# Retention-to-RWKV handover: new scratch layout for the chunk-pair buffers, rotary sum and gated retention output moved from GpSimd to VectorE

A Trainium2 kernel in raw Bass, reviewed for correctness before it was run.

## The reference

~~~python
import jax
import jax.numpy as jnp
from jax import lax
import numpy as np
D_MODEL = 2048
BATCH = 1
SEQ = 256
DEPTH = 1
CHUNK = 64
NORM_EPS = 1e-6
RET_HEADS = 4
RET_DK = 256
RET_DV = 256
RET_QK = RET_HEADS * RET_DK
RET_WIDTH = RET_HEADS * RET_DV
ROPE_BASE = 10000.0
RWKV_HEAD = 64
RWKV_WIDTH = D_MODEL // 2
RWKV_HEADS = RWKV_WIDTH // RWKV_HEAD
DECAY_LORA = 64
AAA_LORA = 64
GATE_LORA = 128
RWKV_COLS = 3 * RWKV_WIDTH + DECAY_LORA + AAA_LORA + GATE_LORA
RWKV_GN_EPS = 64e-5
IN_COLS = 2 * RET_QK + 2 * RET_WIDTH + RWKV_COLS + 2 * D_MODEL
PEER_HEADS = 8
PEER_NKEYS = 128
PEER_NEXPERTS = PEER_NKEYS * PEER_NKEYS
PEER_DQ = 256
PEER_TOPK = 16
PEER_BLOCK = 128
kernel_name = 'hybrid_retention_rwkv7_peer_block'
def _split(z, sizes):
    idx = [int(s) for s in np.cumsum(sizes)[:-1]]
    return jnp.split(z, idx, axis=-1)
def rms_norm(x, w):
    xf = x.astype(jnp.float32)
    y = xf * lax.rsqrt(jnp.mean(xf * xf, axis=-1, keepdims=True) + NORM_EPS)
    return (y * w.astype(jnp.float32)).astype(x.dtype)
def head_norm(z, w, b, eps):
    h, d = z.shape[-2], z.shape[-1]
    zf = z.astype(jnp.float32)
    mu = jnp.mean(zf, axis=-1, keepdims=True)
    var = jnp.mean(jnp.square(zf - mu), axis=-1, keepdims=True)
    y = (zf - mu) * lax.rsqrt(var + eps)
    y = y * w.reshape(h, d).astype(jnp.float32) + b.reshape(h, d).astype(jnp.float32)
    return y.astype(z.dtype)
def rotary(z, pos):
    d = z.shape[-1]
    half = d // 2
    inv_freq = ROPE_BASE ** (-jnp.arange(half, dtype=jnp.float32) * 2.0 / d)
    ang = pos.astype(jnp.float32)[:, None] * inv_freq[None, :]
    cos = jnp.cos(ang)[None, :, None, :]
    sin = jnp.sin(ang)[None, :, None, :]
    zf = z.astype(jnp.float32)
    z1, z2 = zf[..., :half], zf[..., half:]
    return jnp.concatenate([z1 * cos - z2 * sin, z2 * cos + z1 * sin], axis=-1).astype(z.dtype)
def retention_chunkwise(q, k, v):
    b, t, h, dk = q.shape
    nc = t // CHUNK
    log_g = jnp.log(1.0 - jnp.exp2(-5.0 - jnp.arange(h, dtype=jnp.float32)))
    n = jnp.arange(CHUNK, dtype=jnp.float32)
    d_intra = jnp.exp(log_g[:, None, None] * jnp.abs(n[:, None] - n[None, :]))
    q_decay = jnp.exp(log_g[:, None] * (n[None, :] + 1.0))
    k_decay = jnp.exp(log_g[:, None] * (CHUNK - 1.0 - n[None, :]))
    chunk_decay = jnp.exp(log_g * CHUNK)
    def to_chunks(z):
        return z.reshape(b, nc, CHUNK, h, z.shape[-1]).transpose(0, 3, 1, 2, 4)
    qc, kc, vc = to_chunks(q), to_chunks(k), to_chunks(v)
    scores = jnp.einsum('bhcnd,bhcmd->bhcnm', qc, kc) * d_intra[None, :, None].astype(q.dtype)
    o_intra = jnp.einsum('bhcnm,bhcme->bhcne', scores, vc)
    kv = jnp.einsum('bhcmd,bhcme->bhcde', kc * k_decay[None, :, None, :, None].astype(k.dtype), vc)
    kv = jnp.moveaxis(kv, 2, 0).astype(jnp.float32)
    def step(s, kv_c):
        return s * chunk_decay[None, :, None, None] + kv_c, s
    s0 = jnp.zeros((b, h, dk, vc.shape[-1]), jnp.float32)
    _, s_prev = lax.scan(step, s0, kv)
    o_inter = jnp.einsum('bhcnd,cbhde->bhcne', qc * q_decay[None, :, None, :, None].astype(q.dtype),
                         s_prev.astype(q.dtype))
    o = o_intra + o_inter
    return o.transpose(0, 2, 3, 1, 4).reshape(b, t, h, vc.shape[-1])
def rwkv7_time_mix(z, mix, w0, w_up, a0, a_up, g_up, k_k, k_a, r_k, ln_w, ln_b):
    b, t, _ = z.shape
    z_prev = jnp.pad(z, ((0, 0), (1, 0), (0, 0)))[:, :-1]
    z = z + (z_prev - z) * mix
    r, k, v, xw, xa, xg = _split(z, [RWKV_WIDTH, RWKV_WIDTH, RWKV_WIDTH, DECAY_LORA, AAA_LORA, GATE_LORA])
    w = -jax.nn.softplus(-(w0 + jnp.tanh(xw) @ w_up)) - 0.5
    a = jax.nn.sigmoid(a0 + xa @ a_up)
    g = jax.nn.sigmoid(xg) @ g_up
    def heads(u):
        return u.reshape(b, t, RWKV_HEADS, RWKV_HEAD)
    kk = heads(k * k_k)
    kkf = kk.astype(jnp.float32)
    kk = (kkf / jnp.maximum(jnp.sqrt(jnp.sum(kkf * kkf, axis=-1, keepdims=True)), 1e-12)).astype(k.dtype)
    k = k * (1.0 + (a - 1.0) * k_a)
    r, k, v, a = heads(r), heads(k), heads(v), heads(a)
    decay = jnp.exp(-jnp.exp(heads(w).astype(jnp.float32)))
    def step(s, inp):
        r_t, w_t, k_t, v_t, kk_t, a_t = inp
        sa = jnp.einsum('bhij,bhj->bhi', s, -kk_t)
        s = s * w_t[:, :, None, :] + sa[..., None] * (kk_t * a_t)[:, :, None, :] + v_t[..., None] * k_t[:, :, None, :]
        return s, jnp.einsum('bhij,bhj->bhi', s, r_t)
    xs = tuple(jnp.moveaxis(u, 1, 0).astype(jnp.float32) for u in (r, decay, k, v, kk, a))
    s0 = jnp.zeros((b, RWKV_HEADS, RWKV_HEAD, RWKV_HEAD), jnp.float32)
    _, y = lax.scan(step, s0, xs)
    y = jnp.moveaxis(y, 0, 1).astype(z.dtype)
    y = head_norm(y, ln_w, ln_b, RWKV_GN_EPS)
    y = y + jnp.sum(r * k * r_k, axis=-1, keepdims=True) * v
    return y.reshape(b, t, RWKV_WIDTH) * g
def peer(u, w_q, keys_1, keys_2, expert_u, expert_v):
    b, t, d = u.shape
    tok = u.reshape(b * t, d)
    ntok = b * t
    q = (tok @ w_q).reshape(ntok, PEER_HEADS, 2, PEER_DQ // 2)
    s1 = jnp.einsum('nhd,kd->nhk', q[:, :, 0], keys_1).astype(jnp.float32)
    s2 = jnp.einsum('nhd,kd->nhk', q[:, :, 1], keys_2).astype(jnp.float32)
    v1, i1 = lax.top_k(s1, PEER_TOPK)
    v2, i2 = lax.top_k(s2, PEER_TOPK)
    cand = (v1[..., :, None] + v2[..., None, :]).reshape(ntok, PEER_HEADS, PEER_TOPK * PEER_TOPK)
    top, idx = lax.top_k(cand, PEER_TOPK)
    e1 = jnp.take_along_axis(i1, idx // PEER_TOPK, axis=-1)
    e2 = jnp.take_along_axis(i2, idx % PEER_TOPK, axis=-1)
    experts = e1 * PEER_NKEYS + e2
    gates = jax.nn.softmax(top, axis=-1).astype(u.dtype)
    nb = ntok // PEER_BLOCK
    def block(args):
        xb, eb, gb = args
        ue = jnp.take(expert_u, eb, axis=0)
        act = jax.nn.gelu(jnp.einsum('nhkd,nd->nhk', ue, xb), approximate=False) * gb
        return jnp.einsum('nhk,nhkd->nd', act, jnp.take(expert_v, eb, axis=0))
    out = lax.map(block, (tok.reshape(nb, PEER_BLOCK, d),
                          experts.reshape(nb, PEER_BLOCK, PEER_HEADS, PEER_TOPK),
                          gates.reshape(nb, PEER_BLOCK, PEER_HEADS, PEER_TOPK)))
    return out.reshape(b, t, d)
def setup_inputs(seed: int = 0) -> dict:
    key = jax.random.key(seed)
    ks = jax.random.split(key, 32)
    f32 = jnp.float32
    L = DEPTH
    def nrm(k, shape, scale):
        return jax.random.normal(k, shape, f32) * scale
    return {
        'x': nrm(ks[0], (BATCH, SEQ, D_MODEL), 1.0),
        'norm1_w': 1.0 + nrm(ks[1], (L, D_MODEL), 0.02),
        'w_in': nrm(ks[2], (L, D_MODEL, IN_COLS), D_MODEL ** -0.5),
        'ret_gn_w': 1.0 + nrm(ks[3], (L, RET_WIDTH), 0.02),
        'ret_gn_b': nrm(ks[4], (L, RET_WIDTH), 0.02),
        'rwkv_mix': jax.random.uniform(ks[5], (L, RWKV_COLS), f32),
        'rwkv_w0': jax.random.uniform(ks[6], (L, RWKV_WIDTH), f32, -6.0, -1.0),
        'rwkv_w_up': nrm(ks[7], (L, DECAY_LORA, RWKV_WIDTH), 0.5 * DECAY_LORA ** -0.5),
        'rwkv_a0': nrm(ks[8], (L, RWKV_WIDTH), 0.1),
        'rwkv_a_up': nrm(ks[9], (L, AAA_LORA, RWKV_WIDTH), 0.5 * AAA_LORA ** -0.5),
        'rwkv_g_up': nrm(ks[10], (L, GATE_LORA, RWKV_WIDTH), GATE_LORA ** -0.5),
        'rwkv_k_k': 0.85 + nrm(ks[11], (L, RWKV_WIDTH), 0.02),
        'rwkv_k_a': 1.0 + nrm(ks[12], (L, RWKV_WIDTH), 0.02),
        'rwkv_r_k': nrm(ks[13], (L, RWKV_HEADS, RWKV_HEAD), 0.1),
        'rwkv_ln_w': 1.0 + nrm(ks[14], (L, RWKV_WIDTH), 0.02),
        'rwkv_ln_b': nrm(ks[15], (L, RWKV_WIDTH), 0.02),
        'w_ret_branch': nrm(ks[16], (L, RET_WIDTH, D_MODEL), RET_WIDTH ** -0.5),
        'w_rwkv_branch': nrm(ks[17], (L, RWKV_WIDTH, D_MODEL), RWKV_WIDTH ** -0.5),
        'w_out': nrm(ks[18], (L, D_MODEL, D_MODEL), D_MODEL ** -0.5),
        'norm2_w': 1.0 + nrm(ks[19], (L, D_MODEL), 0.02),
        'peer_w_q': nrm(ks[20], (L, D_MODEL, PEER_HEADS * PEER_DQ), D_MODEL ** -0.5),
        'peer_keys_1': nrm(ks[21], (L, PEER_NKEYS, PEER_DQ // 2), (PEER_DQ // 2) ** -0.5),
        'peer_keys_2': nrm(ks[22], (L, PEER_NKEYS, PEER_DQ // 2), (PEER_DQ // 2) ** -0.5),
        'peer_u': nrm(ks[23], (L, PEER_NEXPERTS, D_MODEL), D_MODEL ** -0.5),
        'peer_v': nrm(ks[24], (L, PEER_NEXPERTS, D_MODEL), 0.5),
        'final_norm_w': 1.0 + nrm(ks[25], (D_MODEL,), 0.02),
    }
def reference(x, norm1_w, w_in, ret_gn_w, ret_gn_b, rwkv_mix, rwkv_w0, rwkv_w_up, rwkv_a0,
              rwkv_a_up, rwkv_g_up, rwkv_k_k, rwkv_k_a, rwkv_r_k, rwkv_ln_w, rwkv_ln_b,
              w_ret_branch, w_rwkv_branch, w_out, norm2_w, peer_w_q, peer_keys_1, peer_keys_2,
              peer_u, peer_v, final_norm_w):
    b, t, _ = x.shape
    pos = jnp.arange(t, dtype=jnp.int32)
    for layer in range(DEPTH):
        h = rms_norm(x, norm1_w[layer])
        z = h @ w_in[layer]
        q, k, v, g_ret_out, z_rwkv, gate_ret, gate_rwkv = _split(
            z, [RET_QK, RET_QK, RET_WIDTH, RET_WIDTH, RWKV_COLS, D_MODEL, D_MODEL])
        q = rotary(q.reshape(b, t, RET_HEADS, RET_DK), pos)
        k = rotary(k.reshape(b, t, RET_HEADS, RET_DK), pos) * (RET_DK ** -0.5)
        o_ret = retention_chunkwise(q, k, v.reshape(b, t, RET_HEADS, RET_DV))
        o_ret = head_norm(o_ret, ret_gn_w[layer], ret_gn_b[layer], NORM_EPS).reshape(b, t, RET_WIDTH)
        o_ret = o_ret * jax.nn.silu(g_ret_out)
        o_rwkv = rwkv7_time_mix(z_rwkv, rwkv_mix[layer], rwkv_w0[layer], rwkv_w_up[layer], rwkv_a0[layer],
                                rwkv_a_up[layer], rwkv_g_up[layer], rwkv_k_k[layer], rwkv_k_a[layer],
                                rwkv_r_k[layer], rwkv_ln_w[layer], rwkv_ln_b[layer])
        merged = (jax.nn.sigmoid(gate_ret) * (o_ret @ w_ret_branch[layer])
                  + jax.nn.sigmoid(gate_rwkv) * (o_rwkv @ w_rwkv_branch[layer]))
        x = x + merged @ w_out[layer]
        h2 = rms_norm(x, norm2_w[layer])
        x = x + peer(h2, peer_w_q[layer], peer_keys_1[layer], peer_keys_2[layer], peer_u[layer], peer_v[layer])
    return rms_norm(x, final_norm_w)
_drawn_inputs = setup_inputs
def setup_inputs(seed=0):
    import zlib
    import numpy as np
    out = dict(_drawn_inputs(seed))
    spreads = {}
    factors = {'ret_gn_w': 23.422,
     'ret_gn_b': 23.303,
     'rwkv_w_up': 2.842,
     'rwkv_k_k': 39.667,
     'rwkv_k_a': 3.047,
     'rwkv_ln_w': 26.243,
     'rwkv_ln_b': 24.122,
     'final_norm_w': 20.214,
     'norm2_w': 7.912}
    for name, (base, spread) in spreads.items():
        noise = np.random.default_rng([zlib.crc32(name.encode()), seed]).standard_normal(out[name].shape)
        drawn = base * np.exp(spread * noise) if base else spread * noise
        out[name] = jnp.asarray(drawn.astype(out[name].dtype))
    for name, factor in factors.items():
        out[name] = (out[name] * factor).astype(out[name].dtype)
    return out
~~~

## The kernel before

This version passed the check below.

Parts that the change does not touch are left out, as marked.

~~~python
import numpy as np
import concourse.bass as bass
from concourse import mybir
from contextlib import ExitStack
P = 128
TOK = 256
DM = 2048
KC = DM // P
HEADS = 4
NE = 16384
BLOCKS = NE // P
TOPK = 16
NORM_EPS = 1e-6
GN_EPS = 64e-5
IDENT, IOTA, S1MASK, BDMASK, LEVEL, ONES, COS, SIN = 0, 128, 256, 512, 640, 1408, 1536, 1792
NCONST = 2048
VEC_ROWS = [("norm1_w", 16), ("rwkv_mix", 26), ("ret_gn_w", 8), ("ret_gn_b", 8), ("rwkv_w0", 8), ("rwkv_a0", 8),
            ("rwkv_k_k", 8), ("rwkv_k_a", 8), ("rwkv_r_k", 8), ("rwkv_ln_w", 8), ("rwkv_ln_b", 8)]
VEC = {}
_at = 0
for _name, _rows in VEC_ROWS:
    VEC[_name] = (_at, _rows)
    _at += _rows
VROWS = _at
VEC["norm2_w"] = (VROWS, 16)
NVEC = VROWS + 16
SEG = {"main_rwkv": (0, 0, 13, 4, 0), "main_ret": (52, 13, 16, 4, 0), "gates": (116, 29, 16, 4, 0), "ret": (180, 45, 8, 2, 0), "rwkv": (196, 53, 8, 2, 8),
       "out": (212, 61, 8, 4, 0), "wq": (244, 69, 8, 4, 0)}
U0, V0 = 276, 532
PEEL = {"main_ret": 8, "gates": 4}
PREP_MIX, PREP_LORA_IN, PREP_LORA_W, PREP_DECAY, PREP_EXP, PREP_LORA_A, PREP_A = 3, 12, 14, 16, 20, 21, 23
PREP_SCAN, PREP_KN, PREP_SHIFT, PREP_ROOT = 23, 28, 29, 31
HEAD_SQUARE, HEAD_VAR_MM, HEAD_VAR, HEAD_BONUS_MM, HEAD_ROOT, HEAD_BONUS, HEAD_REST, HEAD_GATE_MM = 2, 4, 6, 9, 9, 11, 13, 15
EXP_AT, PICKED_AT, GATE_AT = 13, 16, 48
GATE_PARTS = ((0, 96), (96, 128))
GATE_BASE = (0, 32)
GATE_STEPS = (4, 8)
V_TURN = 3
# ... lines 39 to 54 left out
def hybrid_block_kernel(nc, a):
    f32, f32r, u32 = mybir.dt.float32, mybir.dt.float32r, mybir.dt.uint32
    ALU, ACT, AX = mybir.AluOpType, mybir.ActivationFunctionType, mybir.AxisListType
    ds = bass.ds
    ctx = ExitStack()
    with ctx:
        def sb(name, shape, dt=f32):
            return ctx.enter_context(nc.sbuf_tensor(name, shape, dt))
        class Sems(dict):
            def __missing__(self, name):
                self[name] = ctx.enter_context(nc.semaphore("s_" + name))
                return self[name]
        S = Sems()
# ... lines 68 to 70 left out
        raw = sb("raw", [P, 4, 1024])
        w_hi = sb("w_hi", [P, 2, 1024], f32r)
        w_lo = sb("w_lo", [P, 2, 1024], f32r)
        cst = sb("cst", [P, NCONST])
        vec = sb("vec", [P, NVEC])
        extra = sb("extra", [P, 1024])
        onehot2 = sb("onehot2", [P, 512])
        small = sb("small", [P, 96])
        PS = ctx.enter_context(nc.psum_tensor("PS", [P, 8, 512], f32))
        x1_dram = nc.dram_tensor("x1_scratch", [TOK, DM], f32, kind="Internal").ap()
        ident = cst[:, IDENT:IDENT + P]
        iota = cst[:, IOTA:IOTA + P]
        bdmask = cst[:, BDMASK:BDMASK + P]
        ones_bd = cst[:, ONES:ONES + P]
        def Z(lo, hi):
            return big[:, lo:hi, :]
        def flat(ap):
            return ap.rearrange("p c n -> p (c n)")
        def half(k):
            return PS[:, k, :].rearrange("p (j n) -> p j n", j=2)
        def per_token(name, lo=0, n=None):
            at, rows = VEC[name]
            n = rows if n is None else n
            return vec[:, at + lo:at + lo + n].unsqueeze(2).broadcast_to([P, n, TOK])
        def v1(name, k):
            return vec[:, VEC[name][0] + k:VEC[name][0] + k + 1]
        def bc(ap, n, axis=1):
            b = ap.unsqueeze(axis)
            shape = list(b.shape)
            shape[axis] = n
            return b.broadcast_to(shape)
        ss, rstd = small[:, 0:2], small[:, 2:4]
        bnst = small[:, 4:10]
        mv = small[:, 10:26].rearrange("p (k c) -> p k c", c=2)
        rs8 = small[:, 26:34]
        pend = small[:, 34:66]
        sums = small[:, 66:82]
        r1 = flat(Z(58, 90))
        r2 = flat(Z(16, 24))
        r3 = flat(Z(24, 32))
        r4 = flat(Z(126, 128))
        place = [
            dict(B1=r1[:, 0:1024], B2=r1[:, 1024:2048], AM=r1[:, 2048:3072], XW=r1[:, 3072:4096], V=r1[:, 4096:4608],
                 Xt=r1[:, 4608:5120], bn=r1[:, 5120:5632], kn=r1[:, 5632:6144], Lm=r1[:, 6144:6656], S=extra[:, 512:768]),
            dict(B1=r1[:, 6656:7680], V=r1[:, 7680:8192], B2=r2[:, 0:1024], AM=r2[:, 1024:2048], XW=r3[:, 0:1024],
                 Xt=r3[:, 1024:1536], bn=r3[:, 1536:2048], kn=r4, Lm=extra[:, 0:512], S=extra[:, 768:1024]),
        ]
        def two(ap):
            return ap.rearrange("p (n w c) -> p n w c", n=4, w=2)
        def one(ap):
            return ap.rearrange("p (n c) -> p n c", n=4)
        B1 = [two(d["B1"]) for d in place]
        B2 = [two(d["B2"]) for d in place]
        AM = [two(d["AM"]) for d in place]
        AS = [two(d["XW"]) for d in place]
        X = [one(d["XW"][:, 0:512]) for d in place]
        Wn = [one(d["XW"][:, 512:1024]) for d in place]
        beta_bd, kappa_bd = X, Wn
        Vn = [one(d["V"]) for d in place]
        Xt = [one(d["Xt"]) for d in place]
        v_bd = Xt
        alpha_bd = [AM[g][:, :, 1, :] for g in range(2)]
        bn_ = [one(d["bn"]) for d in place]
        kn_ = [one(d["kn"]) for d in place]
        Lm = [one(d["Lm"]) for d in place]
        St = [d["S"].rearrange("p (n c) -> p n c", n=2) for d in place]
        keysT = flat(Z(49, 50))
        SC = [flat(Z(50 + 8 * t, 58 + 8 * t)).rearrange("p (j k) -> p j k", k=P) for t in range(2)]
        eg = extra[:, 0:768].rearrange("p (w n) -> p w n", w=3)
        hotA = cst[:, S1MASK:S1MASK + 1024].rearrange("p (n e) -> p n e", n=8)
        hotB = [cst[:, S1MASK + 1024:S1MASK + 1536].rearrange("p (n e) -> p n e", n=4),
                onehot2[:, :].rearrange("p (n e) -> p n e", n=4)]
        block = ctx.enter_context(nc.Block())
        def seg_loop(eng, name, body, peel=1):
            u0, g0, ng, ku, _ = SEG[name]
            def pair(t, count=2):
                for j in range(count):
                    body(t, t * 2 + j, t * (ku // 2) + u0 // 4 + (j if ku == 4 else 0), j)
            run_loop(eng, 0, ng // 2, pair, peel)
            if ng % 2:
                pair(ng // 2, 1)
        def unit_slot(ku, j, kq):
            return kq if ku == 4 else 2 * j + kq
        @block.sync
        def _(sp):
            sp.dma_start(flat(Z(90, 106)).rearrange("p (a n) -> p a n", a=2),
                         a["x"][0].rearrange("(a p) n -> p a n", p=P)).then_inc(S["x_in"], 16)
            at = 0
# ... lines 159 to 183 left out
            sp.dma_start(flat(Z(122, 126)), a["rwkv_g_up"][0]).then_inc(S["gup_in"], 16)
            sp.wait_ge(S["rot_done"], 2)
            sp.dma_start(flat(Z(82, 90)), a["ret_decay"]).then_inc(S["decay_in"], 16)
            load_seg("gates", w_in, 58 * P)
# ... lines 188 to 228 left out
        def _(pe):
# ... lines 230 to 286 left out
                        last = pe.matmul(half(4 + k // 2)[:, k % 2, :], up[64:128, k * P:(k + 1) * P], big[64:128, 56, :],
                                         start=True, stop=True)
                        if k % 2:
                            last.then_inc(S["lora_a"], 1)
                if unit == PREP_KN:
                    pe.wait_ge(S["sq_done"], 2)
                    pe.wait_ge(S["a_done"], 8)
                    for q in range(4):
                        last = pe.matmul(PS[:, 4 + q, :], ones_bd, flat(Z(82 + 2 * q, 84 + 2 * q)), start=True, stop=True)
                    last.then_inc(S["kn_done"], 1)
            project("main_ret", 0, rwkv_between)
            pe.wait_ge(S["proj_evac"], 29)
            for bank in range(4):
                tt, q = bank // 2, bank % 2
                for c in range(4):
                    last = pe.transpose(PS[:, bank, c * P:(c + 1) * P], big[:, 16 + 4 * q + c, tt * P:(tt + 1) * P], ident)
                last.then_inc(S["vT_done"], 1)
            pe.wait_ge(S["rot_done"], 2)
            pe.wait_ge(S["kn_read"], 2)
            for h in range(HEADS):
                for mt in range(2):
                    for kc in range(2):
                        last = pe.matmul(half(4 + h)[:, mt, :], big[:, 8 + 2 * h + kc, mt * P:(mt + 1) * P],
                                         big[:, 2 * h + kc, :], start=kc == 0, stop=kc == 1)
                last.then_inc(S["sc_done"], 1)
            sT = Z(66, 74).rearrange("p (h m) n -> p h m n", m=2)
            vtok = Z(74, 82).rearrange("p (m h) n -> p m h n", m=2)
            pe.wait_ge(S["vtok"], 4)
            for h in range(HEADS):
                pe.wait_ge(S["st_done"], h + 1)
                for nt in range(2):
                    for mt in range(2):
                        last = pe.matmul(half(h)[:, nt, :], sT[:, h, mt, nt * P:(nt + 1) * P], vtok[:, mt, h, :],
                                         start=mt == 0, stop=mt == 1)
                last.then_inc(S["o_done"], 1)
            pe.wait_ge(S["on_done"], 8)
            for h in range(HEADS):
                for ec in range(2):
                    for nt in range(2):
                        last = pe.transpose(PS[:, 4 + h, ec * 256 + nt * P:ec * 256 + (nt + 1) * P],
                                            big[:, 58 + 2 * h + nt, ec * P:(ec + 1) * P], ident)
                last.then_inc(S["oT_done"], 1)
            def pairs(i):
                for g in range(2):
                    b = 4 * g
                    pe.wait_ge(S[f"prep{g}"], i + 1)
                    wait_past(pe, S[f"ye{g}"], i * 2)
                    wait_past(pe, S[f"st{g}"], i * 2)
                    for q, lhs in enumerate((beta_bd, kappa_bd)):
                        for n in range(4):
                            for w, src in enumerate((114, 90)):
                                rhs = big[:, ds(i * 2 + (src + g), 1), n * 64:(n + 1) * 64].broadcast_to([P, 2, 64])
                                col = (n % 2) * 256 + w * P
                                last = pe.matmul(PS[:, b + 2 * q + n // 2, col:col + P], lhs[g][:, n, :], rhs, start=True, stop=True)
                    last.then_inc(S[f"s1{g}"], 1)
                for g in range(2):
                    b = 4 * g
                    pe.wait_ge(S[f"s1e{g}"], i * 4 + 4)
                    for w, src in enumerate((v_bd, alpha_bd, beta_bd, kappa_bd)):
                        for n in range(4):
                            last = pe.transpose(PS[:, b + w, n * P:(n + 1) * P], src[g][:, n, :], ident)
                    last.then_inc(S[f"s2{g}"], 1)
                for g in range(2):
                    b = 4 * g
                    pe.wait_ge(S[f"va{g}"], i * 2 + 2)
                    pe.wait_ge(S[f"xt1{g}"], i + 1)
                    for n in range(4):
                        last = pe.transpose(PS[:, b, n * P:(n + 1) * P], Xt[g][:, n, :], ident)
                    last.then_inc(S[f"xp{g}"], 1)
                for lv in range(5):
                    for g in range(2):
                        b = 4 * g
                        pe.wait_ge(S[f"lm{g}"], i * 5 + lv + 1)
                        if lv == 0:
                            pe.wait_ge(S[f"xc{g}"], i * 10 + 1)
                        else:
                            pe.wait_ge(S[f"xc{g}"], i * 10 + 2 * lv + 1)
                        for n in range(4):
                            last = pe.matmul(PS[:, b + 1, n * P:(n + 1) * P], Lm[g][:, n, :], X[g][:, n, :], start=True, stop=True)
                        last.then_inc(S[f"w{g}"], 1)
                    for g in range(2):
                        b = 4 * g
                        if lv == 0:
                            pe.wait_ge(S[f"bk{g}"], i * 2 + 2)
                        pe.wait_ge(S[f"wn{g}"], i * 5 + lv + 1)
                        if lv < 4:
                            for n in range(4):
                                pe.matmul(PS[:, b + 2, n * P:(n + 1) * P], Xt[g][:, n, :], Wn[g][:, n, :], start=True, stop=True)
                        for n in range(4):
                            last = pe.matmul(PS[:, b + 3, n * P:(n + 1) * P], Wn[g][:, n, :], Xt[g][:, n, :], start=True, stop=True)
                        last.then_inc(S[f"xx{g}"], 1)
                for g in range(2):
                    b = 4 * g
                    for n in range(4):
                        last = pe.matmul(PS[:, b, n * P:(n + 1) * P], B2[g][:, n, 0, :], Vn[g][:, n, :], start=True, stop=True)
                    last.then_inc(S[f"mv{g}"], 1)
                for g in range(2):
# ... lines 384 to 386 left out
                    for n in range(4):
                        last = pe.matmul(PS[:, b + 1 + n // 2, (n % 2) * 256:(n % 2 + 1) * 256], Xt[g][:, n, :],
                                         AM[g][:, n, :, :], start=True, stop=True)
                    last.then_inc(S[f"as{g}"], 1)
                for g in range(2):
                    b = 4 * g
                    pe.wait_ge(S[f"asc{g}"], i * 2 + 2)
                    for n in range(4):
# ... lines 395 to 397 left out
                        pe.matmul(PS[:, b, cols], bn_[g][:, n, :], AS[g][:, n, 1, :], start=False, stop=True)
                        last = pe.matmul(PS[:, b + 1, cols], AS[g][:, n, 0, :], B1[g][:, n, 1, :], start=True, stop=True)
                    last.then_inc(S[f"f{g}"], 1)
                def y_chunk(g, n, state):
                    out = PS[:, 4 * g + 2, n * P:(n + 1) * P]
                    if state is not None:
                        pe.matmul(out, state, B2[g][:, n, 0, :], start=True, stop=False)
                    pe.matmul(out, AS[g][:, n, 1, :], B1[g][:, n, 1, :], start=state is None, stop=False)
                    return pe.matmul(out, Vn[g][:, n, :], B2[g][:, n, 1, :], start=False, stop=True)
                for n in range(4):
                    for g in range(2):
                        state = [None, B1[g][:, 0, 0, :], St[g][:, 0, :], St[g][:, 1, :]][n]
                        if n == 0:
                            pe.wait_ge(S[f"fe{g}"], i * 4 + 4)
                        if n >= 2:
                            pe.wait_ge(S[f"st{g}"], i * 2 + n - 1)
                        if n in (1, 2):
                            pe.matmul(PS[:, 4 * g + 3, n * P:(n + 1) * P], Lm[g][:, n, :], state, start=True,
                                      stop=True).then_inc(S[f"ch{g}"], 1)
                        last = y_chunk(g, n, state)
# ... lines 418 to 562 left out
        def _(act):
# ... lines 564 to 655 left out
            vtok = flat(Z(74, 82))
            act.wait_ge(S["rot_done"], 2)
            for bank in range(4):
                act.wait_ge(S["vT_done"], bank + 1)
                act.activation(vtok[:, bank * 512:(bank + 1) * 512], PS[:, bank, :], ACT.Copy).then_inc(S["vtok"], 1)
            act.wait_ge(S["proj_evac"], 29)
            act.activation(Z(24, 32), Z(24, 32), ACT.Silu).then_inc(S["silu"], 1)
            act.wait_ge(S["on_var"], 1)
            act.activation(rs8, rs8, ACT.Sqrt).then_inc(S["on_sqrt"], 1)
            with act.Fori(0, 4) as i:
# ... lines 666 to 672 left out
                for lv in range(5):
                    for g in range(2):
                        act.wait_ge(S[f"xx{g}"], i * 5 + lv + 1)
                        if lv < 4:
                            act.activation(X[g], PS[:, 4 * g + 2, :].rearrange("p (n c) -> p n c", n=4), ACT.Copy).then_inc(S[f"xc{g}"], 1)
                        act.activation(Xt[g], PS[:, 4 * g + 3, :].rearrange("p (n c) -> p n c", n=4), ACT.Copy).then_inc(S[f"xc{g}"], 1)
                for g in range(2):
                    act.wait_ge(S[f"mv{g}"], i + 1)
                    act.activation(AM[g][:, :, 1, :], PS[:, 4 * g, :].rearrange("p (n c) -> p n c", n=4), ACT.Copy).then_inc(S[f"mvc{g}"], 1)
                for g in range(2):
                    act.wait_ge(S[f"as{g}"], i + 1)
# ... lines 684 to 750 left out
                        u = it * 4 + (V0 + h * BLOCKS + k)
                        act.wait_ge(S["half_used"], u * 2 - 2)
                        act.activation(act_hi[:, k % 2, :], big[:, 4 * it + k, :] if isinstance(it, int) else
                                       big[:, ds(it * 4 + k, 1), :].rearrange("p a n -> p (a n)"), ACT.Copy).then_inc(S["act2_hi"], 1)
                        for hh in range(2):
                            hi(it + (V0 + h * BLOCKS) // 4, k, hh)
                if h == 0:
                    act.wait_ge(S["gated0"], 32)
                    act.wait_ge(S["gated1"], 32)
                    run_loop(act, 0, GATE_PARTS[1][0] // 4, v_hi)
                    act.wait_ge(S["gated0"], 64)
                    act.wait_ge(S["gated1"], 64)
                    with act.Fori(GATE_PARTS[1][0] // 4, BLOCKS // 4) as it:
                        v_hi(it)
                else:
                    run_loop(act, 0, BLOCKS // 4, v_hi)
            act.wait_ge(S["res_done"], 4)
            norm_root([flat(Z(8 * tt, 8 * tt + 8)) for tt in range(2)], [flat(Z(40, 48)), flat(Z(48, 56))], 2)
        @block.gpsimd
        def _(pool):
            ch = Chain(pool, S["pool_chain"])
            z, d = Z(48, 58), Z(74, 84)
            pool.wait_ge(S["proj_evac"], 13)
            pool.tensor_tensor(d[:, :, 1:TOK], z[:, :, 0:TOK - 1], z[:, :, 1:TOK], ALU.subtract)
            ch.link(pool.tensor_scalar(d[:, :, 0:1], z[:, :, 0:1], -1.0, None, ALU.mult))
            ch.link(pool.tensor_tensor(d, d, per_token("rwkv_mix", 16, 10), ALU.mult))
            pool.tensor_tensor(z, z, d, ALU.add).then_inc(S["mixB"], 1)
            pool.memset(Z(106, 114), 0.0).then_inc(S["d1_zero"], 1)
            pool.wait_ge(S["mixA"], 4)
            pp = Z(66, 74).rearrange("p c (n t) -> p (c n) t", t=64)
            pool.memset(pp[:, :, 0:1], 1.0).then_inc(S["pprev1"], 1)
            pool.wait_ge(S["a_done"], 8)
            for k in range(8):
                last = pool.tensor_scalar(big[:, 58 + k, :], big[:, 74 + k, :], 1.0, v1("rwkv_k_a", k), ALU.subtract, ALU.mult)
            last.then_inc(S["ka"], 1)
            pool.wait_ge(S["pre_done"], 1)
            QK = Z(0, 16).rearrange("p (a w) n -> p a w n", w=2)
            sinb = bc(cst[:, SIN:SIN + TOK], 8)
            pool.wait_ge(S["proj_evac"], 29)
            pool.wait_ge(S["const_in"], 16)
            pool.tensor_tensor(Z(66, 74), QK[:, :, 1, :], sinb, ALU.mult).then_inc(S["rot_sin"], 1)
            pool.tensor_tensor(Z(82, 90), QK[:, :, 0, :], sinb, ALU.mult).then_inc(S["rot_sin"], 1)
            pool.wait_ge(S["rot_cos"], 2)
            pool.wait_ge(S["rot_sin"], 2)
            pool.tensor_tensor(QK[:, :, 1, :], Z(74, 82), Z(82, 90), ALU.add).then_inc(S["rot_done"], 1)
            for h in range(2):
                pool.wait_ge(S["oret_pre"], 4 * h + 4)
                pool.wait_ge(S["silu"], 1)
                pool.wait_ge(S["sc_done"], 4)
                last = pool.tensor_tensor(Z(4 * h, 4 * h + 4), Z(66 + 4 * h, 70 + 4 * h), Z(24 + 4 * h, 28 + 4 * h), ALU.mult)
                last.then_inc(S["oret"], 1)
            pool.wait_ge(S["oret"], 2)
            eye = bc(ident, 4)
            def level(lv):
                return bc(cst[:, LEVEL + (lv - 1) * P:LEVEL + lv * P], 4)
            n0 = ch.n
            def pairs(i):
                ch.n, ch.offset = n0, i * 2
                for g in range(2):
                    wait_past(pool, S[f"y{g}"], i)
                    for src, dst in ((106, beta_bd), (98, kappa_bd), (48, v_bd), (114, alpha_bd)):
                        rows = big[:, ds(i * 2 + (src + g), 1), :].rearrange("p a (n t) -> p (a n) t", n=4)
                        last = pool.tensor_tensor(dst[g].rearrange("p n (h t) -> p n h t", h=2), bc(rows, 2, 2),
                                                  bc(bdmask.rearrange("p (h t) -> p h t", h=2), 4), ALU.mult)
                    last.then_inc(S[f"prep{g}"], 1)
                for g in range(2):
                    pool.wait_ge(S[f"s1e{g}"], i * 4 + 2)
                    ch.link(pool.tensor_tensor(Lm[g], B1[g][:, :, 0, :], level(1), ALU.mult))
                    pool.wait_ge(S[f"s2{g}"], i + 1)
                    pool.tensor_tensor(Xt[g], eye, Lm[g], ALU.subtract).then_inc(S[f"xt1{g}"], 1)
                for lv in range(2, 7):
                    for g in range(2):
                        if lv == 2:
                            pool.wait_ge(S[f"xt1{g}"], i + 1)
                        else:
                            pool.wait_ge(S[f"w{g}"], i * 5 + lv - 2)
                        pool.tensor_tensor(Lm[g], B1[g][:, :, 0, :], level(lv), ALU.mult).then_inc(S[f"lm{g}"], 1)
                assert ch.n == n0 + 2
            run_loop(pool, 0, 4, pairs)
            ch.offset, ch.n = 0, n0 + 8
            ch.link(pool.tensor_tensor(Z(32, 40), Z(32, 40), Z(40, 48), ALU.mult))
            pool.tensor_tensor(Z(32, 40), Z(32, 40), per_token("rwkv_r_k"), ALU.mult).then_inc(S["rk_done"], 1)
        @block.vector
        def _(dve):
            ch = Chain(dve, S["dve_chain"])
            link = ch.link
            def lo(m, slot, hh):
                dve.wait_ge(S["unit_hi"], m * 8 + 2 * slot + hh + 1)
                cols = slice(hh * 512, (hh + 1) * 512)
                dve.tensor_tensor(w_lo[:, slot % 2, cols], raw[:, slot, cols], w_hi[:, slot % 2, cols].bitcast(f32),
                                  ALU.subtract).then_inc(S["unit_split"], 1)
            def split_seg(name, evac=None, between=None, before_last=None):
                u0, g0, ng, ku, _ = SEG[name]
                def body(t, g, m, j):
# ... lines 845 to 864 left out
            def norm(nth):
                dve.wait_ge(S["norm_sum"], 2 * nth + 2)
                dve.tensor_scalar(ss, ss, 1.0 / DM, NORM_EPS, ALU.mult, ALU.add).then_inc(S["norm_mean"], 1)
                dve.wait_ge(S["norm_root"], nth + 1)
                dve.reciprocal(rstd, rstd).then_inc(S["norm_rstd"], 1)
# ... lines 870 to 885 left out
            def shift_steps():
                dve.wait_ge(S["proj_evac"], 13)
                for q in range(0, 16, 4):
# ... lines 889 to 893 left out
                    yield
                    dve.tensor_tensor(z, z, d, ALU.add).then_inc(S["mixA"], 1)
                    yield
                dve.wait_ge(S["mixA"], 4)
# ... lines 898 to 904 left out
            def decay_steps():
# ... lines 906 to 912 left out
                for q in range(2):
                    dve.tensor_tensor_scan(flat(cut(98)[q]), flat(cut(90)[q]), flat(cut(106)[q]), 0.0, ALU.mult,
                                           ALU.add).then_inc(S["scan_done"], 1)
                    yield
                dve.wait_ge(S["scan_done"], 2)
# ... lines 918 to 927 left out
                    yield
                for q in range(8):
                    link(dve.reciprocal(cut(82, 1)[q], cut(82, 1)[q]))
                    yield
                for q in range(2):
                    link(dve.tensor_tensor(cut(114)[q], cut(114)[q], cut(82)[q], ALU.mult))
                    yield
                dve.wait_ge(S["ka"], 1)
                for q in range(2):
                    link(dve.scalar_tensor_tensor(flat(cut(40)[q]), flat(cut(58)[q]), 1.0, flat(cut(40)[q]), ALU.add, ALU.mult))
                    yield
                for q in range(2):
                    link(dve.tensor_tensor(cut(74)[q], cut(74)[q], cut(114)[q], ALU.mult))
                    yield
                dve.wait_ge(S["pprev"], 2)
                dve.wait_ge(S["pprev1"], 1)
                for q in range(2):
                    link(dve.tensor_tensor(cut(98)[q], cut(40)[q], cut(106)[q], ALU.mult))
                    yield
                for q in range(2):
                    dve.tensor_tensor(cut(106)[q], cut(74)[q], cut(106)[q], ALU.mult)
                    yield
                for q in range(2):
                    last = dve.tensor_tensor(cut(114)[q], cut(114)[q], cut(66)[q], ALU.mult)
                    yield
                last.then_inc(S["pre_done"], 1)
            shift, decay = shift_steps(), decay_steps()
            def rwkv_between(unit):
                if unit >= PREP_MIX:
                    next(shift, None)
                if unit >= PREP_SCAN:
                    next(decay, None)
            split_seg("main_ret", None, rwkv_between)
            assert next(decay, "ended") == "ended" and next(shift, "ended") == "ended"
            QK = Z(0, 16).rearrange("p (a w) n -> p a w n", w=2)
            cosb = bc(cst[:, COS:COS + TOK], 8)
            dve.wait_ge(S["proj_evac"], 29)
            dve.tensor_tensor(Z(58, 66), QK[:, :, 0, :], cosb, ALU.mult).then_inc(S["rot_cos"], 1)
            dve.tensor_tensor(Z(74, 82), QK[:, :, 1, :], cosb, ALU.mult).then_inc(S["rot_cos"], 1)
            dve.wait_ge(S["rot_cos"], 2)
            dve.wait_ge(S["rot_sin"], 2)
            dve.tensor_tensor(QK[:, :, 0, :], Z(58, 66), Z(66, 74), ALU.subtract).then_inc(S["rot_done"], 1)
            dve.wait_ge(S["decay_in"], 16)
            for h in range(HEADS):
                dve.wait_ge(S["sc_done"], h + 1)
                dve.tensor_tensor(Z(66 + 2 * h, 68 + 2 * h), half(4 + h), Z(82 + 2 * h, 84 + 2 * h), ALU.mult).then_inc(S["st_done"], 1)
            for h in range(HEADS):
                dve.wait_ge(S["o_done"], h + 1)
                for nt in range(2):
                    link(dve.bn_stats(bnst, half(h)[:, nt, :]))
                    link(dve.bn_aggr(mv[:, 2 * h + nt, :], bnst))
            dve.tensor_scalar(rs8, mv[:, :, 1], NORM_EPS, None, ALU.add).then_inc(S["on_var"], 1)
            dve.wait_ge(S["on_sqrt"], 1)
            link(dve.reciprocal(rs8, rs8))
            for k in range(8):
                dve.tensor_scalar(big[:, 58 + k, :], half(k // 2)[:, k % 2, :], mv[:, k, 0:1], rs8[:, k:k + 1], ALU.subtract,
                                  ALU.mult).then_inc(S["on_done"], 1)
            for k in range(8):
                dve.wait_ge(S["oT_done"], k // 2 + 1)
                dve.tensor_scalar(big[:, 66 + k, :], half(4 + k // 2)[:, k % 2, :], v1("ret_gn_w", k), v1("ret_gn_b", k),
                                  ALU.mult, ALU.add).then_inc(S["oret_pre"], 1)
            s1mask = bc(cst[:, S1MASK:S1MASK + 256], 2)
            eye4 = bc(ident, 4)
            with dve.Fori(0, 4) as i:
                for g in range(2):
                    dve.wait_ge(S[f"s1{g}"], i + 1)
                    for q, dst in enumerate((B1, B2)):
                        for n2 in range(2):
                            dve.tensor_tensor(dst[g][:, 2 * n2:2 * n2 + 2, :, :].rearrange("p n w c -> p n (w c)"),
                                              half(4 * g + 2 * q + n2), s1mask, ALU.mult).then_inc(S[f"s1e{g}"], 1)
                for g in range(2):
                    dve.wait_ge(S[f"s2{g}"], i + 1)
                    for w, dst in enumerate((Vn[g], AM[g][:, :, 0, :])):
                        dve.tensor_copy(dst, one(PS[:, 4 * g + w, :])).then_inc(S[f"va{g}"], 1)
                for lv in range(5):
                    for g in range(2):
                        dve.wait_ge(S[f"w{g}"], i * 5 + lv + 1)
                        dve.tensor_tensor(Wn[g], eye4, one(PS[:, 4 * g + 1, :]), ALU.subtract).then_inc(S[f"wn{g}"], 1)
                for g in range(2):
                    dve.wait_ge(S[f"f{g}"], i + 1)
                    dve.tensor_tensor(Lm[g], one(PS[:, 4 * g + 3, :]), eye4, ALU.add).then_inc(S[f"fe{g}"], 1)
                    pe4 = pend[:, ds(i * 8 + 4 * g, 4)].unsqueeze(2).broadcast_to([P, 4, P])
                    dve.tensor_tensor(B1[g][:, :, 0, :], one(PS[:, 4 * g, :]), pe4, ALU.mult).then_inc(S[f"fe{g}"], 1)
                    for h in range(2):
                        rows = slice(64 * h, 64 * h + 64)
                        dve.tensor_tensor(B2[g][rows, :, 0, 64 * h:64 * h + 64], one(PS[rows, 4 * g + 1, :])[:, :, 64 * h:64 * h + 64],
                                          big[rows, ds(i * 2 + (90 + g), 1), :].rearrange("p a (n t) -> p (a n) t", n=4),
                                          ALU.add).then_inc(S[f"fe{g}"], 1)
                for n in (1, 2):
                    for g in range(2):
                        dve.wait_ge(S[f"ch{g}"], i * 2 + n)
                        if n == 1:
                            dve.wait_ge(S[f"fe{g}"], i * 4 + 4)
                        dve.scalar_tensor_tensor(St[g][:, n - 1, :], PS[:, 4 * g + 3, n * P:(n + 1) * P],
                                                 pend[:, ds(i * 8 + (4 * g + n), 1)], B1[g][:, n, 0, :], ALU.mult,
                                                 ALU.add).then_inc(S[f"st{g}"], 1)
            def banks(lo_, q):
                return flat(Z(lo_ + 4 * q, lo_ + 4 * q + 4)).rearrange("p (q n) -> p q n", q=2)
            def mean_steps():
                dve.wait_ge(S["ym_done"], 1)
                for q in range(2):
                    dve.scalar_tensor_tensor(banks(58, q), PS[:, 4 + 2 * q:6 + 2 * q, :], -1.0 / 64, banks(114, q), ALU.mult,
                                             ALU.add).then_inc(S["yc_done"], 1)
                    yield
            def var_steps():
                dve.wait_ge(S["yv_done"], 1)
                for q in range(2):
                    dve.tensor_scalar(banks(74, q), PS[:, 4 + 2 * q:6 + 2 * q, :], 1.0 / 64, GN_EPS, ALU.mult,
                                      ALU.add).then_inc(S["yvar"], 1)
                    yield
            def bonus_steps():
# ... lines 1039 to 1042 left out
            def rest_steps():
# ... lines 1044 to 1050 left out
                for k in range(8):
                    last = dve.tensor_scalar(big[:, 58 + k, :], big[:, 58 + k, :], v1("rwkv_ln_w", k), v1("rwkv_ln_b", k), ALU.mult, ALU.add)
                    if k % 2:
                        link(last)
                        yield
                dve.wait_ge(S["bonus_read"], 2)
                for q in range(2):
                    link(dve.tensor_tensor(cut(58)[q], cut(58)[q], cut(66)[q], ALU.add))
                    yield
                dve.wait_ge(S["gate_up"], 1)
# ... lines 1061 to 1076 left out
            def evac_rwkv(g, par):
                dve.tensor_tensor(chunks2(g, 98), PS[:, 2 * par:2 * par + 2, 0:TOK], chunks2(g, 98), ALU.mult).then_inc(S["proj_evac"], 1)
                dve.wait_ge(S["proj_evac"], g + (SEG["rwkv"][1] + 1))
                dve.tensor_tensor(chunks2(g, 58), chunks2(g, 82), chunks2(g, 98), ALU.add).then_inc(S["merged"], 1)
            dve.wait_ge(S["proj_evac"], 45)
            split_seg("ret", evac_ret)
# ... lines 1083 to 1086 left out
            for gi in range(8):
                dve.wait_ge(S["dT_done"], gi + 1)
                cols = slice(gi * 512, (gi + 1) * 512)
                dve.tensor_tensor(flat(Z(90, 106))[:, cols], flat(Z(90, 106))[:, cols], PS[:, gi, :], ALU.add).then_inc(S["x1_done"], 1)
            norm(1)
            to_channels(16, "x2T_done", "h2T", "norm2_w")
# ... lines 1093 to 1118 left out
            def pick_steps():
                dve.wait_ge(S["x1_out"], 16)
                for tt in range(2):
# ... lines 1122 to 1129 left out
                    link(dve.tensor_tensor(cand, vv[:, :, 0, :].unsqueeze(3).broadcast_to([P, 8, 16, 16]),
                                           vv[:, :, 1, :].unsqueeze(2).broadcast_to([P, 8, 16, 16]), ALU.add))
                    yield
                    yield from top16(cand.rearrange("p h i j -> p h (i j)"), 8, top, tix)
# ... lines 1134 to 1140 left out
                    for w in range(2):
# ... lines 1142 to 1145 left out
                        yield
                        link(dve.tensor_reduce(big[:, 66 + 2 * w + tt, 0:P].rearrange("p (h k) -> p h k", h=8), oh, AX.X, ALU.add))
                        yield
                    link(dve.tensor_copy(sums[:, 8 * tt:8 * tt + 8], top[:, :, 0]))
                    dve.tensor_tensor(top, top, sums[:, 8 * tt:8 * tt + 8].unsqueeze(2).broadcast_to([P, 8, 16]),
                                      ALU.subtract).then_inc(S["topm"], 1)
            def softmax_rest(tt):
                top = places(tt)[3]
                total = sums[:, 8 * tt:8 * tt + 8]
                dve.wait_ge(S["gexp"], tt + 1)
                link(dve.tensor_reduce(total, top, AX.X, ALU.add))
                link(dve.reciprocal(total, total))
                dve.tensor_tensor(top, top, total.unsqueeze(2).broadcast_to([P, 8, 16]), ALU.mult).then_inc(S["picked"], 1)
# ... lines 1159 to 1237 left out
            for tt in range(2):
                x1 = flat(Z(8 * tt, 8 * tt + 8)).rearrange("p (h q n) -> p h q n", h=2, q=2)
                for h in range(2):
                    dve.tensor_tensor(x1[:, h], x1[:, h], PS[:, 4 * h + 2 * tt:4 * h + 2 * tt + 2, :], ALU.add).then_inc(S["res_done"], 1)
            norm(2)
            dve.wait_ge(S["norm_rstd"], 3)
# ... lines 1244 to 1275 left out
_INS = ["x", "norm1_w", "w_in", "ret_gn_w", "ret_gn_b", "rwkv_mix", "rwkv_w0", "rwkv_w_up", "rwkv_a0", "rwkv_a_up",
        "rwkv_g_up", "rwkv_k_k", "rwkv_k_a", "rwkv_r_k", "rwkv_ln_w", "rwkv_ln_b", "w_ret_branch", "w_rwkv_branch",
        "w_out", "norm2_w", "peer_w_q", "peer_keys_1", "peer_keys_2", "peer_u", "peer_v", "final_norm_w"]
def kernel(**inputs):
# ... lines 1280 to 1288 left out
    for key, v in arrays.items():
        args[key[3:]] = nc.dram_tensor(key, v.shape, _mybir.dt.from_np(v.dtype), kind="ExternalInput").ap()
    args["out"] = nc.dram_tensor("out_0", (1, TOK, DM), _mybir.dt.float32, kind="ExternalOutput").ap()
# ... lines 1292 to 1295 left out
~~~

## The change

The change lets GpSimd begin the block-diagonal operands of the RWKV pair loop while VectorE is still normalising the retention output. The pair buffers are re-laid so that what GpSimd writes first falls on regions freed by the `vT` transposes and the retention matmuls, while buffers filled later fall on regions that VectorE itself finishes with. The second rotary half and the product with the silu gate move to VectorE, GpSimd waits only on `vT_done` and `o_done`, and TensorE takes its own wait on `oret_pre` before it reuses the banks.

~~~diff
--- before.py
+++ after.py
@@ -109,12 +109,12 @@
         r2 = flat(Z(16, 24))
         r3 = flat(Z(24, 32))
         r4 = flat(Z(126, 128))
         place = [
-            dict(B1=r1[:, 0:1024], B2=r1[:, 1024:2048], AM=r1[:, 2048:3072], XW=r1[:, 3072:4096], V=r1[:, 4096:4608],
-                 Xt=r1[:, 4608:5120], bn=r1[:, 5120:5632], kn=r1[:, 5632:6144], Lm=r1[:, 6144:6656], S=extra[:, 512:768]),
-            dict(B1=r1[:, 6656:7680], V=r1[:, 7680:8192], B2=r2[:, 0:1024], AM=r2[:, 1024:2048], XW=r3[:, 0:1024],
-                 Xt=r3[:, 1024:1536], bn=r3[:, 1536:2048], kn=r4, Lm=extra[:, 0:512], S=extra[:, 768:1024]),
+            dict(B1=r1[:, 0:1024], B2=r1[:, 1024:2048], V=r1[:, 2048:2560], bn=r1[:, 2560:3072], kn=r1[:, 3072:3584],
+                 Lm=r1[:, 3584:4096], XW=r1[:, 4096:5120], Xt=r1[:, 5120:5632], AM=r1[:, 5632:6656], S=extra[:, 512:768]),
+            dict(AM=r1[:, 6656:7680], V=r1[:, 7680:8192], XW=r2[:, 0:1024], Xt=r2[:, 1024:1536], bn=r2[:, 1536:2048],
+                 B1=r3[:, 0:1024], B2=r3[:, 1024:2048], kn=r4, Lm=extra[:, 0:512], S=extra[:, 768:1024]),
         ]
         def two(ap):
             return ap.rearrange("p (n w c) -> p n w c", n=4, w=2)
         def one(ap):
@@ -325,8 +325,9 @@
                     for nt in range(2):
                         last = pe.transpose(PS[:, 4 + h, ec * 256 + nt * P:ec * 256 + (nt + 1) * P],
                                             big[:, 58 + 2 * h + nt, ec * P:(ec + 1) * P], ident)
                 last.then_inc(S["oT_done"], 1)
+            pe.wait_ge(S["oret_pre"], 8)
             def pairs(i):
                 for g in range(2):
                     b = 4 * g
                     pe.wait_ge(S[f"prep{g}"], i + 1)
@@ -789,18 +790,10 @@
             pool.wait_ge(S["proj_evac"], 29)
             pool.wait_ge(S["const_in"], 16)
             pool.tensor_tensor(Z(66, 74), QK[:, :, 1, :], sinb, ALU.mult).then_inc(S["rot_sin"], 1)
             pool.tensor_tensor(Z(82, 90), QK[:, :, 0, :], sinb, ALU.mult).then_inc(S["rot_sin"], 1)
-            pool.wait_ge(S["rot_cos"], 2)
-            pool.wait_ge(S["rot_sin"], 2)
-            pool.tensor_tensor(QK[:, :, 1, :], Z(74, 82), Z(82, 90), ALU.add).then_inc(S["rot_done"], 1)
-            for h in range(2):
-                pool.wait_ge(S["oret_pre"], 4 * h + 4)
-                pool.wait_ge(S["silu"], 1)
-                pool.wait_ge(S["sc_done"], 4)
-                last = pool.tensor_tensor(Z(4 * h, 4 * h + 4), Z(66 + 4 * h, 70 + 4 * h), Z(24 + 4 * h, 28 + 4 * h), ALU.mult)
-                last.then_inc(S["oret"], 1)
-            pool.wait_ge(S["oret"], 2)
+            pool.wait_ge(S["vT_done"], 4)
+            pool.wait_ge(S["o_done"], 4)
             eye = bc(ident, 4)
             def level(lv):
                 return bc(cst[:, LEVEL + (lv - 1) * P:LEVEL + lv * P], 4)
             n0 = ch.n
@@ -966,8 +959,10 @@
             dve.tensor_tensor(Z(74, 82), QK[:, :, 1, :], cosb, ALU.mult).then_inc(S["rot_cos"], 1)
             dve.wait_ge(S["rot_cos"], 2)
             dve.wait_ge(S["rot_sin"], 2)
             dve.tensor_tensor(QK[:, :, 0, :], Z(58, 66), Z(66, 74), ALU.subtract).then_inc(S["rot_done"], 1)
+            dve.wait_ge(S["rot_sin"], 2)
+            dve.tensor_tensor(QK[:, :, 1, :], Z(74, 82), Z(82, 90), ALU.add).then_inc(S["rot_done"], 1)
             dve.wait_ge(S["decay_in"], 16)
             for h in range(HEADS):
                 dve.wait_ge(S["sc_done"], h + 1)
                 dve.tensor_tensor(Z(66 + 2 * h, 68 + 2 * h), half(4 + h), Z(82 + 2 * h, 84 + 2 * h), ALU.mult).then_inc(S["st_done"], 1)
@@ -985,8 +980,11 @@
             for k in range(8):
                 dve.wait_ge(S["oT_done"], k // 2 + 1)
                 dve.tensor_scalar(big[:, 66 + k, :], half(4 + k // 2)[:, k % 2, :], v1("ret_gn_w", k), v1("ret_gn_b", k),
                                   ALU.mult, ALU.add).then_inc(S["oret_pre"], 1)
+            dve.wait_ge(S["oret_pre"], 8)
+            dve.wait_ge(S["silu"], 1)
+            dve.tensor_tensor(Z(0, 8), Z(66, 74), Z(24, 32), ALU.mult).then_inc(S["oret"], 1)
             s1mask = bc(cst[:, S1MASK:S1MASK + 256], 2)
             eye4 = bc(ident, 4)
             with dve.Fori(0, 4) as i:
                 for g in range(2):
~~~

## The check

The check is the build for the chip, then a run in the instruction-level simulator with its race detector on. The run must end, and the outputs must be finite and agree with the reference within bounds. The ways it can end:

A. it passes
B. a data race: two accesses to the same memory (SBUF, PSUM or DRAM) that nothing orders, a PSUM bank conflict among them
C. a semaphore race: a wait that different increments can meet, or an increment or clear that is not ordered with a wait and can change what the wait sees
D. deadlock or hang: instructions wait on each other for ever, whether the build finds the cycle, the simulator stops, or the run times out
E. NaN or inf turns up in an output or on the way
F. wrong values: finite, but they differ from the reference by more than the check allows
G. a read of memory that was never written or still holds another tile's data, or an access out of bounds
H. the build refuses the kernel: no space, an operand or instruction that the hardware rules do not allow, or a check of the builder such as low-precision accumulation
I. the chip stops the program with an error

## The review, before the run

**Layout.** r1 is Z(58,90), r2 is Z(16,24), r3 is Z(24,32).
- Set 0: B1 58–62, B2 62–66, V 66–68, bn 68–70, kn 70–72, Lm 72–74, XW 74–78, Xt 78–80, AM 80–84.
- Set 1: AM 84–88, V 88–90, XW 16–20, Xt 20–22, bn 22–24, B1 24–28, B2 28–32, kn 126–128, Lm in `extra`.
- All slices are disjoint and sized right, so ordering from trip to trip is as before.

**GpSimd's early writes.** The first `prep` writes Z(74,88) and Z(16,22).
- Z(74,82) held `vtok`, last read by the retention matmuls. `pool.wait_ge(S["o_done"], 4)` covers it.
- Z(82,88) held the decay mask, read by the `st_done` products. TensorE waited for `st_done` 4 before `o_done` 4. Safe.
- Z(16,24) was read by the transposes that raise `vT_done` to 4. Safe.
- Lm[0] lands on Z(72,74), which the gated product reads. GpSimd waits on `s1e0` at 2, raised by later VectorE instructions. Safe.

**Rotary sum.** VectorE has waited for `rot_cos` 2 and `rot_sin` 2. `rot_done` still reaches 2, so the decay DMA, ACT's `vtok` copies and the score matmuls stay behind both halves. The repeated `rot_sin` wait is harmless.

**PSUM.** The first pair matmuls write banks 0–7. Banks 0–3 are free by `on_done` 8. Banks 4–7 were read for `oret_pre`, which `pe.wait_ge(S["oret_pre"], 8)` now covers.

**Gated product.** It writes Z(0,8). q there was read by the scores, and VectorE passed `sc_done` 4. Its inputs are covered by `oret_pre` 8 and `silu` 1. The later branch projection sits behind `s1e` from subsequent VectorE instructions.

**The doubtful place.** `dve.tensor_tensor(Z(0, 8), Z(66, 74), Z(24, 32), ALU.mult)` reads Z(24,32). In trip 0, g = 1, VectorE then writes B1[1] and B2[1], exactly Z(24,32). Between them lie the `s1` waits and the four g = 0 evacuations.
- `s1` for g = 1 comes from TensorE, which waited on `prep1` and `oret_pre` 8. Neither follows the product.
- TensorE waits on `s1e` only at the s2 stage, after these writes.
- The product raises `oret` to 1, but no visible line waits on it. The old code ended with `pool.wait_ge(S["oret"], 2)`, and that wait is gone without a VectorE replacement.

So a read and a later overwrite on one engine are ordered by program order alone. The Trainium skill's VectorE page measures only that same-engine read-after-write is unsafe without a semaphore. An in-order engine would probably survive this write-after-read on silicon.

This kernel nevertheless guards such pairs elsewhere. `pool.wait_ge(S[f"xt1{g}"], i + 1)` exists only to protect Lm from its own engine's read. The link on the `cut(98)` product protects `cut(106)` before it is overwritten. No visible same-engine overwrite goes unguarded in the version that passed. A detector that wants a completed semaphore between two conflicting accesses would report this pair.

V[0] over Z(66,68) is safer: its `s2` wait follows `s1e0` at 4, hence the product.

**Deadlock.** Visible waits close without a cycle: `rot_sin` → `rot_done` → `sc_done` → `st_done` → `o_done` → `prep`. `oret` now totals 1 instead of 2, so an omitted wait for 2 would hang. None is visible.

**Post-loop reuse.** The rewrites of Z(58,90) follow TensorE's final y matmuls, the last readers of these buffers.

**Numerics.** The arithmetic is unchanged; only the engine differs.

Least trusted: the product's read of Z(24,32) against B1[1]/B2[1].

Chances: A 34%, B 49%, C 1%, D 11%, E 1%, F 2%, G 1%, H 1%, I 0%.

Forecast: B

## The result

The version failed with a data race.

~~~text
RaceCondition: Single-core race (core 0)
WRITE(big) without proper synchronization with prior op READ(big) which is DVE instruction #347, but this WRITE is only synchronized with DVE instructions through #346.
Prior Instruction I-11792 : DVE TensorTensor wait:S[s_silu]>=1 out=[dt.float32@big_set:[[32768, 128], [1, 2048]]] in=[dt.float32@big_set+16896:[[32768, 128], [1, 2048]], dt.float32@big_set+6144:[[32768, 128], [1, 2048]]] op=AluOpType.mult  update:S[s_oret]++1
Current Instruction I-11806 : DVE TensorTensor wait:S[s_s11]>=R[DVE_tmp_11798] out=[dt.float32@big_set+6144:[[32768, 128], [1, 512]]] in=[dt.float32@PS_set+2048:[[4096, 128], [1, 512]], dt.float32@cst_set+256:[[2048, 128], [0, 2], [1, 256]]] op=AluOpType.mult  update:S[s_s1e1]++1
~~~

## The repair

A later version passed the same check. Against the failing version:

~~~diff
--- before.py
+++ after.py
@@ -980,18 +980,19 @@
             for k in range(8):
                 dve.wait_ge(S["oT_done"], k // 2 + 1)
                 dve.tensor_scalar(big[:, 66 + k, :], half(4 + k // 2)[:, k % 2, :], v1("ret_gn_w", k), v1("ret_gn_b", k),
                                   ALU.mult, ALU.add).then_inc(S["oret_pre"], 1)
             dve.wait_ge(S["oret_pre"], 8)
             dve.wait_ge(S["silu"], 1)
             dve.tensor_tensor(Z(0, 8), Z(66, 74), Z(24, 32), ALU.mult).then_inc(S["oret"], 1)
             s1mask = bc(cst[:, S1MASK:S1MASK + 256], 2)
             eye4 = bc(ident, 4)
+            dve.wait_ge(S["oret"], 1)
             with dve.Fori(0, 4) as i:
                 for g in range(2):
                     dve.wait_ge(S[f"s1{g}"], i + 1)
                     for q, dst in enumerate((B1, B2)):
                         for n2 in range(2):
                             dve.tensor_tensor(dst[g][:, 2 * n2:2 * n2 + 2, :, :].rearrange("p n w c -> p n (w c)"),
                                               half(4 * g + 2 * q + n2), s1mask, ALU.mult).then_inc(S[f"s1e{g}"], 1)
                 for g in range(2):
                     dve.wait_ge(S[f"s2{g}"], i + 1)
~~~

## Why

**The two accesses.** One partition of `big` is 32768 elements, and a chunk is 256.
- The prior instruction reads offset 6144 = 24·256 for 2048 elements, which is Z(24,32). It also reads 16896 = 66·256. It raises `s_oret`, so it is the new line `dve.tensor_tensor(Z(0, 8), Z(66, 74), Z(24, 32), ALU.mult).then_inc(S["oret"], 1)`.
- The current instruction writes 512 elements at 6144 from PSUM offset 2048, which is bank 4, and raises `s_s1e1`. That is g = 1, q = 0, n2 = 0: the first half of B1[1], which the new layout puts at `B1=r3[:, 0:1024]`.

**Why nothing orders them.** Both run on VectorE. The write waits only on `s11`.
- TensorE raises `s11` after `prep1` and after `pe.wait_ge(S["oret_pre"], 8)`.
- GpSimd raises `prep1` after `vT_done` 4 and `o_done` 4. Both are TensorE events from before the product.
- `oret_pre` reaches 8 at the k = 7 normalisation, the data instruction just before the product.

So what the write can know of VectorE's progress ends one step short of the product. This fits "only synchronized with DVE instructions through #346", with the product as #347. That #346 is the k = 7 instruction is a reading, because the message does not name it.

The four g = 0 evacuations in between write Z(58,66) and add no wait that covers the product.

This is trip 0. In trip 1, TensorE has already waited for `s1e1` at 4 from trip 0, and VectorE raised those increments after the product.

**How the change opened it.** Two edits meet here.
- Before, GpSimd did the product and then ran `pool.wait_ge(S["oret"], 2)` before any `prep`. `prep` gated `s1`, so every buffer of the pair loop lay behind the product.
- The move took that wait away. `oret` is still raised, once, but no line shown waits on it.
- The new layout then put B1[1] and B2[1] on Z(24,32), the silu gate that the product reads. In the old layout Z(24,32) held XW, Xt and bn of set 1, and B1[1] lay at `r1[:, 6656:7680]`, which is Z(84,88).

**The repair.** One line does it: `dve.wait_ge(S["oret"], 1)` before the `Fori`. The product raises `oret` to exactly 1 on completion, so VectorE enters the loop only after the product has finished with Z(24,32). This covers all four g = 1 writes of trip 0 to B1[1] and B2[1], not only the reported one. The later version passed the same check.

It supplies the missing order and is no suppression of the report. The other lines of that hunk are context. The layout, the moved rotary sum and TensorE's `oret_pre` wait stay as they were in the failing version.

**What is not settled.** The tool message shows one conflict. The other three g = 1 evacuations have the same gap by the code, but no run reports them. Placing the wait just before the g = 1 evacuations would also order the pair and might let the g = 0 ones start sooner (not run).

## On a chip

Probably only the checker objects: this is a write after a read on one VectorE queue with four other VectorE instructions between. The Trainium skill's PSUM page calls that queue strict FIFO. Its VectorE page describes a pipeline flush after each instruction, though a next one that is not held starts earlier, and the stale data it measures between instructions is for a read after a write, removed by a single intervening instruction. No chip measurement of this write-after-read is shown, so harmlessness is an inference.

## The review in hindsight

The review was right and named the pair that the tool reported. The deciding step was to map B1[1] and B2[1] to "exactly Z(24,32)" and then to ask what `s1` for g = 1 rests on: "TensorE, which waited on `prep1` and `oret_pre` 8. Neither follows the product." Seeing that `oret` was still raised, while `pool.wait_ge(S["oret"], 2)` had gone "without a VectorE replacement", pointed straight at the line the repair adds.

The review also looked at how the passing version treats overwrites on one engine, such as the `xt1` wait and the linked product, and inferred that the detector wants a semaphore there. The tool's message confirms that for this VectorE pair.

Its safe verdicts on V[0] and Lm[0] rest on a semaphore raised by a later VectorE instruction. The message's "through #346" fits that way of counting.

## What to carry to other kernels

When an operation moves from one engine to another, list every buffer whose order depended on the old engine's wait, including buffers reached only through a third engine. Moving an operation onto the engine that later overwrites its input does not by itself satisfy this race detector: here VectorE's program order alone did not count as an ordering for a write after a read. A semaphore that is raised and no longer waited on after such a move should be followed up. If the same change also moves buffers, compare each new first write with the last reads of the old contents.
